# A change to a kernel

A Trainium2 kernel in Tile. Each change is traced through the code before it is run; then its result is given, and at the end why.

## The inputs

From the reference program:

~~~python
D_MODEL = 1024
BATCH = 1
SEQ = 256
DEPTH = 2
DEC_BATCH = 8
DEC_SEQ = 8
PAST_LEN = 256
PAGE_SIZE = 128
D_MIX = D_MODEL
HEAD_DIM = 64
D_ATT = (3 * D_MIX) // 8
D_REC = (3 * D_MIX) // 8
D_CONV = D_MIX - D_ATT - D_REC
N_HEADS_ATT = D_ATT // HEAD_DIM
N_HEADS_REC = D_REC // HEAD_DIM
DILATED_BRANCHES = ((128, 1), (512, 4), (2048, 16))
WIN_MAX = max(w for w, _ in DILATED_BRANCHES)
ROPE_THETA = 10000.0
CONV_WIDTH = 3
D_FF = -(-8 * D_MODEL // (3 * 256)) * 256
D_IN_PROJ = 3 * D_ATT + 4 * D_REC + 3 * D_CONV
Q_BLOCK = 128
REC_CHUNK = 64
NORM_EPS = 1e-6
kernel_name = 'hymba_dilated_hgrn2_shortconv_step'
_drawn_inputs = setup_inputs
def setup_inputs(seed: int = 0) -> dict:
    key = jax.random.key(seed)
    ks = jax.random.split(key, 20)
    wbuf = min(WIN_MAX, PAST_LEN)
    f32 = jnp.float32
    nrm = lambda k, s: jax.random.normal(k, s, f32)
    return {
        'x_prompt': nrm(ks[0], (BATCH, SEQ, D_MODEL)),
        'x_sample': nrm(ks[1], (DEC_BATCH, DEC_SEQ, D_MODEL)),
        'cache_k': nrm(ks[2], (DEPTH, DEC_BATCH, wbuf, N_HEADS_ATT, HEAD_DIM)),
        'cache_v': nrm(ks[3], (DEPTH, DEC_BATCH, wbuf, N_HEADS_ATT, HEAD_DIM)),
        'state_hgrn': 0.5 * nrm(ks[4], (DEPTH, DEC_BATCH, N_HEADS_REC, HEAD_DIM, HEAD_DIM)),
        'state_conv': nrm(ks[5], (DEPTH, DEC_BATCH, CONV_WIDTH - 1, D_CONV)),
        'c_prompt': nrm(ks[6], (BATCH, D_MODEL)),
        'c_sample': nrm(ks[7], (DEC_BATCH, D_MODEL)),
        'w_ada': 0.5 * D_MODEL ** -0.5 * nrm(ks[8], (DEPTH, D_MODEL, 6 * D_MODEL)),
        'b_ada': 0.01 * nrm(ks[9], (DEPTH, 6 * D_MODEL)),
        'w_in': D_MODEL ** -0.5 * nrm(ks[10], (DEPTH, D_MODEL, D_IN_PROJ)),
        'conv_w': CONV_WIDTH ** -0.5 * nrm(ks[11], (DEPTH, CONV_WIDTH, D_CONV)),
        'conv_b': 0.01 * nrm(ks[12], (DEPTH, D_CONV)),
        'hgrn_lb_logits': 0.5 * nrm(ks[13], (DEPTH, D_REC)),
        'hgrn_norm_w': 1.0 + 0.01 * nrm(ks[14], (DEPTH, D_REC)),
        'w_out': D_MIX ** -0.5 * nrm(ks[15], (DEPTH, D_MIX, D_MODEL)),
        'w_ffn_in': D_MODEL ** -0.5 * nrm(ks[16], (DEPTH, D_MODEL, 2 * D_FF)),
        'w_ffn_out': D_FF ** -0.5 * nrm(ks[17], (DEPTH, D_FF, D_MODEL)),
        'final_norm_w': 1.0 + 0.01 * nrm(ks[18], (D_MODEL,)),
    }
def setup_inputs(seed=0):
    import zlib
    import numpy as np
    out = dict(_drawn_inputs(seed))
    spreads = {}
    factors = {}
    for name, (base, spread) in spreads.items():
        noise = np.random.default_rng([zlib.crc32(name.encode()), seed]).standard_normal(out[name].shape)
        drawn = base * np.exp(spread * noise) if base else spread * noise
        out[name] = jnp.asarray(drawn.astype(out[name].dtype))
    for name, factor in factors.items():
        out[name] = (out[name] * factor).astype(out[name].dtype)
    return out
~~~

## The kernel

This version passes the check below. Parts that the changes do not touch are left out, as marked.

~~~python
from contextlib import ExitStack
import numpy as np
import concourse.bass as bass
import concourse.tile as tile
from concourse import mybir
from concourse._compat import with_exitstack
FT = mybir.dt.float32
FR = mybir.dt.float32r
I32 = mybir.dt.int32
AF = mybir.ActivationFunctionType
OP = mybir.AluOpType
AX = mybir.AxisListType
DEPTH, DM, SEQ, NB, DS, PAST = 2, 1024, 256, 8, 8, 256
NS = NB * DS
T = SEQ + NS
KT = DM // 128
HD = 64
DA = 384
DC = 256
NP = 3
DFF = 2816
KF = DFF // 128
DIN = 3 * DA + 4 * DA + 3 * DC
EPS = 1e-6
LEVELS = 7
RING, WSP = 7, 4
SLOT = 1024
QA, KA, VA, QR, FRG, IR, GR, BC, CC, XC = 0, 3, 6, 9, 12, 15, 18, 21, 23, 25
WIN_TILES = [t + i for t, n in ((FRG, 3), (QR, 3), (IR, 3), (KA, 3), (QA, 3), (VA, 3), (GR, 3), (CC, 2), (XC, 2), (BC, 2))
             for i in range(n)]
# ... lines 31 to 37 stand in the diff
    plan = []
    def ada(n):
        for _ in range(n):
            plan.append(next(units))
    for l in range(DEPTH):
        n = len(WIN_TILES)
        if l == 0:
            for b in range(4):
                plan += [("ada0", b, h) for h in range(4)]
                plan += [("w0", b, j) for j in range(2)]
# ... lines 48 to 54 stand in the diff
        for i in range(KT):
            plan.append(("wout", l, i))
# ... lines 57 to 66 stand in the diff
@with_exitstack
def trunk(ctx, tc, A):
    nc = tc.nc
    PS = bass.MemoryType.PSUM
    pinned = {"tensor"}
    class Engine:
        def __init__(self, name):
            self.name, self.engine = name, getattr(nc, name)
        def __getattr__(self, op):
            f = getattr(self.engine, op)
            def call(*args, **kw):
                r = f(*args, **kw)
                if self.name in pinned:
# ... lines 80 to 82 left out
    V, S, G, P, D = (Engine(n) for n in ("vector", "scalar", "gpsimd", "tensor", "sync"))
    consts = ctx.enter_context(tc.tile_pool(name="consts", bufs=1))
    ring = ctx.enter_context(tc.tile_pool(name="ring", bufs=RING))
    wsp = ctx.enter_context(tc.tile_pool(name="wsp", bufs=WSP))
    work = ctx.enter_context(tc.tile_pool(name="work", bufs=2))
    psum = ctx.enter_context(tc.tile_pool(name="psum", bufs=1, space=PS))
    def ps_mm():
        return psum.tile([128, 512], FT, name="mm", tag="mm", bufs=3)
    def ps_s(shape):
        return psum.tile(list(shape), FT, name="s", tag="s", bufs=2)
    def bank_s():
        return ps_s([128, 512])
    def ps_t(shape):
        return psum.tile(list(shape), FT, name="t", tag="t", bufs=2)
    def ps_a(shape):
        return psum.tile(list(shape), FT, name="a", tag="a", bufs=1)
    def tmp(n=T):
        t = work.tile([128, T], FT, name="tmp", tag="tmp", bufs=5)
        return t[:, :n]
    def slot(e):
        kind, l, i = e
        if kind == "wfo":
            k0, n = WFO_PARTS[i % 4]
            o = 128 * (i // 4 * KF + k0)
            return A["wfo"][l, 128 * o:128 * (o + 128 * n)].rearrange("(p n) -> p n", p=128), 128 * n
        if kind == "w0":
            j0, j1 = START[i]
# ... lines 110 to 119 stand in the diff
        i = state["split"]
        assert i < state["load"], i
        raw, n = raws.pop(i), slot(items[i])[1]
        hi = wsp.tile([128, SLOT], FR, name="whi")
        lo = wsp.tile([128, SLOT], FR, name="wlo")
        state["out"] += 1
        S.activation(hi[:, :n], raw[:, :n], AF.Copy)
        ready[i] = (hi, lo)
        state["split"] += 1
        def low():
            V.tensor_tensor(lo[:, :n], raw[:, :n], hi[:, :n], op=OP.subtract)
            state["freed"] += 1
        return low
    def pump():
# ... lines 134 to 144 stand in the diff
                state["load"] += 1
                did = True
            i = state["split"]
            if i < min(state["load"], state["hold"]):
                if items[i][0] in ("ada", "ada0"):
                    state["split"] += 1
                    did = True
                elif state["out"] < WSP:
                    split()()
                    did = True
            if not did:
                return
    def next_kind():
        return items[state["take"]][0] if state["take"] < len(items) else None
    def take_raw():
        pump()
        i = state["take"]
# ... lines 162 to 168 stand in the diff
        while next_kind() in ("ada", "ada0"):
            cluster()
        pump()
        i = state["take"]
        assert items[i][0] == kind, (items[i], kind)
        state["take"] += 1
        return ready.pop(i)
    def free(n=1):
# ... lines 177 to 206 stand in the diff
            cluster()
        flush()
    cT = consts.tile([128, KT, 32], FT, name="cT")
    x = consts.tile([128, KT, T], FT, name="x")
    C = {}
    def split_cols(t, cols):
        c = 0
        for name, n in cols:
            C[name] = t[:, c:c + n]
            c += n
    early_cols = [("ident", 128), ("fold", 36), ("fold0", 18), ("bada", DEPTH * 48), ("logits", 2 * NP)]
    early = consts.tile([128, sum(n for _, n in early_cols)], FT, name="early")
    split_cols(early, early_cols)
    ident, fold, fold0 = C["ident"], C["fold"], C["fold0"]
    bada = C["bada"].rearrange("p (l t) -> p l t", l=DEPTH)
    logits = C["logits"].rearrange("p (l c) -> p l c", l=2)
# ... lines 223 to 234 stand in the diff
            P.matmul(ps[32 * j:32 * j + 32, :], sil[:, k, :], raw[:, 256 * j:256 * j + 256],
                     start=first, stop=last, skip_group_check=True)
        free_raw(e)
        if not last:
            return None
        bank = ada_ps[0]
        def copy():
            sb = tmp(256)
            S.activation(sb, ps, AF.Copy)
            return lambda: end(sb)
        def end(sb):
            fd = fold0 if kind == "ada0" else fold
            n = fd.shape[1]
            pt = bank[:, 256:256 + 2 * n].rearrange("p (j b) -> p j b", b=9)
            for s in range(2):
                P.matmul(pt.rearrange("p (j s) b -> p s j b", s=2)[:, s], sb[:, 128 * s:128 * s + 128],
                         fd.rearrange("p (j b) -> p j b", b=9), start=True, stop=True, skip_group_check=True)
            if kind == "ada0":
                groups = [(0, 2 * u, 0, 1, 0.0), (0, 8 + 2 * u, 1, 2, 1.0)]
            else:
                l, part = ADA_UNITS[u]
                groups = [(l, 8 * part, 0, 4, 1.0 if part in (1, 4) else 0.0)]
            for l, t0, j0, j1, one in groups:
                n = 2 * (j1 - j0)
# ... lines 259 to 268 stand in the diff
        return ends
    ones = consts.tile([128, 128], FT, name="ones")
    V.memset(ones, 1.0)
    bones = consts.tile([128, 128], FT, name="bones")
    V.memset(bones, 0.0)
    for i in (0, 64):
        V.memset(bones[i:i + 64, i:i + 64], 1.0)
    eps = consts.tile([128, 1], FT, name="eps")
    V.memset(eps, EPS)
    junk = consts.tile([128, 1], FT, name="junk")
# ... lines 279 to 282 left out
        (whi, wlo), (xhi, xlo) = w, xs
        P.matmul(out, whi, xhi, start=start, stop=False)
        P.matmul(out, whi, xlo, start=False, stop=False)
        P.matmul(out, wlo, xhi, start=False, stop=stop)
    def mtile(kind, xs, order=None, bank=None, last=False):
        pieces = cut(take(kind), KT)
        ps = (bank or ps_mm)()
# ... lines 290 to 295 left out
    def take3(kind):
        return [cut(take(kind), KT) for _ in range(3)]
# ... lines 298 to 310 left out
    def start():
        begin()
        begin_sum()
        m = Modulation(0, begin_rb(), 0, 8)
        m.us_norm(V, 0, 2)
        def block(b, fold, low):
            fold()
            ka, kb = 2 * b, 2 * b + 1
# ... lines 319 to 327 stand in the diff
            m.us_low(ka, kb + 1)
            low()
            m.scaled(kb)
            m.high(kb)
            m.low(kb)
            split()()
            pump()
        for _ in range(3):
            ada_step()
        fold = ada_step()()
        warm(2)
        block(0, fold, split())
        banks = [ps_mm() for _ in range(3)] + [bank_s(), bank_s(), ps_t([128, 512]), ps_t([128, 512])]
        warm(5, banks[-1])
        for b in range(4):
# ... lines 343 to 345 left out
                pieces += [[(hi[:, c:c + 128], lo[:, c:c + 128]) for c in (256 * j, 256 * j + 128)]
                           for j in range(j1 - j0)]
            todo = []
            for j0, j1 in START:
                for i in range(2):
                    k = 2 * b + i
# ... lines 352 to 358 stand in the diff
                        if n == at[i]:
                            copy = ada_step()
                    if n == at[3]:
                        fold, low = copy(), split()
                    if n == at[4]:
                        block(b + 1, fold, low)
                P.matmul(banks[j][:, :T], w, a, start=k == 0 and x_part == w_part == 0, stop=k == KT - 1 and w_part == 1)
            state["out"] -= 2
            if b == 1:
                lower_bounds()
        state["hold"] = len(items)
        pump()
        return banks
    def hilo(hi, lo, src):
        S.activation(hi, src, AF.Copy)
        V.tensor_tensor(lo, src, hi, op=OP.subtract)
    sums = {}
    def add_square(k):
        if k == 0:
            sums["acc"] = work.tile([128, T], FT, name="sqacc", bufs=1)
            S.activation(sums["acc"], x[:, 0], AF.Square)
        elif k < KT - 1:
            sq = tmp()
            S.activation(sq, x[:, k], AF.Square)
            G.tensor_tensor(sums["acc"], sums["acc"], sq, op=OP.add)
        else:
            table(AF.Abs_reciprocal_sqrt, x[:, KT - 2, 0:1])
            sums["last"] = tmp()
            S.activation(sums["last"], x[:, k], AF.Square)
    def inv_rms(y, ps, width):
        S.activation(y, ps, AF.Abs_reciprocal_sqrt, bias=eps, scale=1.0 / width)
        t = tmp()
        V.scalar_tensor_tensor(t, ps, EPS * width, y, op0=OP.add, op1=OP.mult)
        V.scalar_tensor_tensor(t, t, -0.5 / width, y, op0=OP.mult, op1=OP.mult)
        V.scalar_tensor_tensor(y, t, 1.5, y, op0=OP.add, op1=OP.mult)
    def table(func, dep):
        S.activation(junk, dep, func)
    def per_seq(l, t):
        return mod[l][:, t, 1:9, None].to_broadcast([128, NB, DS])
    def seqs(ap):
        return ap.rearrange("p (b t) -> p b t", b=NB)
    hh = consts.tile([128, KT, T], FR, name="hh")
    hl = consts.tile([128, KT, T], FR, name="hl")
    h = [(hh[:, k], hl[:, k]) for k in range(KT)]
    class Modulation:
        def __init__(self, l, rb, sh, sc):
            self.l, self.rb, self.sh, self.sc, self.ts = l, rb, sh, sc, {}
        def scaled(self, k):
            self.ts[k] = tmp(SEQ)
            V.scalar_tensor_tensor(self.ts[k], x[:, k, :SEQ], mod[self.l][:, self.sc + k, 0:1], self.rb[:, :SEQ],
                                   op0=OP.mult, op1=OP.mult)
        def high(self, k):
            S.activation(hh[:, k, :SEQ], self.ts[k], AF.Identity, bias=mod[self.l][:, self.sh + k, 0:1], scale=1.0)
        def low(self, k):
            V.scalar_tensor_tensor(hl[:, k, :SEQ], self.ts[k], mod[self.l][:, self.sh + k, 0:1], hh[:, k, :SEQ],
                                   op0=OP.add, op1=OP.subtract)
        def us_seq(self, E, src, part, k0, k1, op):
            E.tensor_tensor(us_all[:, k0:k1].rearrange("p k (b t) -> p k b t", b=NB),
                            src[:, k0:k1].rearrange("p k (b t) -> p k b t", b=NB),
                            mod[self.l][:, part + k0:part + k1, 1:9, None].to_broadcast([128, k1 - k0, NB, DS]), op=op)
        def us_scale(self, E, k0, k1, first=False):
            self.us_seq(E, x[:, :, SEQ:] if first else us_all, self.sc, k0, k1, OP.mult)
        def us_shift(self, E, k0, k1):
            self.us_seq(E, us_all, self.sh, k0, k1, OP.add)
        def us_norm(self, E, k0, k1, first=True):
            E.tensor_tensor(us_all[:, k0:k1], x[:, k0:k1, SEQ:] if first else us_all[:, k0:k1],
                            self.rb[:, None, SEQ:].to_broadcast([128, k1 - k0, NS]), op=OP.mult)
        def us_high(self, k0, k1):
            S.activation(hh[:, k0:k1, SEQ:], us_all[:, k0:k1], AF.Copy)
        def us_low(self, k0, k1):
            V.tensor_tensor(hl[:, k0:k1, SEQ:], us_all[:, k0:k1], hh[:, k0:k1, SEQ:], op=OP.subtract)
    us_all = consts.tile([128, KT, NS], FT, name="us_all")
    def norm(finish, l=None, sh=None, sc=None, kind=None):
        pinned.update(("vector", "scalar"))
# ... lines 433 to 439 stand in the diff
        ps = ps_t([128, T])
        P.matmul(ps, ones, sums["acc"], start=True, stop=False)
        P.matmul(ps, ones, sums["last"], start=False, stop=True)
# ... lines 443 to 449 stand in the diff
            m.us_shift(V, 0, 2)
            m.us_high(0, 2)
            m.scaled(1)
            m.low(0)
            m.us_low(0, 2)
            m.high(1)
            m.low(1)
            m.us_norm(G, 2, KT, first=False)
            m.us_shift(G, 2, KT)
            folds = [end() for end in ends]
        free()
        pinned.difference_update(("vector", "scalar"))
        if not kind:
            return m.rb
        def before(k):
            if k > 1:
                m.scaled(k)
# ... lines 467 to 472 left out
            if k == 1:
                for done in folds:
                    done()
            if k == KT - 1:
                table(AF.Silu if kind == "wfi" else AF.Sigmoid, hl[:, k, 0:1].bitcast(FT))
        return group, before
    def residual(l, g, m, ps):
        t = work.tile([128, NS], FT, name="rt")
        V.tensor_tensor(seqs(t), seqs(ps[:, SEQ:T]), per_seq(l, g + m), op=OP.mult)
        V.scalar_tensor_tensor(x[:, m, :SEQ], ps[:, :SEQ], mod[l][:, g + m, 0:1], x[:, m, :SEQ],
                               op0=OP.mult, op1=OP.add)
        V.tensor_tensor(x[:, m, SEQ:], x[:, m, SEQ:], t, op=OP.add)
        add_square(m)
    def warm(n, bank=None):
# ... lines 487 to 494 stand in the diff
        D.dma_start(early, A["early"])
        pump()
        S.activation(sil, cT, AF.Silu)
        table(AF.Abs_reciprocal_sqrt, sil[:, 0, 0:1])
        sums["sq"] = [work.tile([128, T], FT, name="sqacc", bufs=1)] + [tmp() for _ in range(4)]
        sums["sq"] += [wsp.tile([128, SLOT], FR, name="whi")[:, :T].bitcast(FT) for _ in range(3)]
        for k, sq in enumerate(sums["sq"]):
            if k in (2, 4, 6):
                V.tensor_tensor(sq, x[:, k], x[:, k], op=OP.mult)
            else:
                S.activation(sq, x[:, k], AF.Square)
    def begin_sum():
        sums["ps"] = ps_t([128, T])
        for k, sq in enumerate(sums["sq"]):
            P.matmul(sums["ps"], ones, sq, start=k == 0, stop=k == KT - 1)
    def begin_rb():
        rb = work.tile([128, T], FT, name="rstd", bufs=1)
        inv_rms(rb, sums["ps"], DM)
        return rb
    late_cols = [("cos", T), ("sin", T), ("Bp", 384), ("Bs", PAST + 32), ("bmask", NB), ("sel", 64),
                 ("convw", DEPTH * 8), ("normw", DEPTH * NP), ("fnw", KT)]
    late = consts.tile([128, sum(n for _, n in late_cols)], FT, name="late")
    masks = consts.tile([128, LEVELS, 64], I32, name="masks")
    split_cols(late, late_cols)
    cos, sin, Bp, Bs, bmask, fnw = (C[n] for n in ("cos", "sin", "Bp", "Bs", "bmask", "fnw"))
    sel = C["sel"].rearrange("p (h c) -> p h c", h=2)
    convw = C["convw"].rearrange("p (l j i) -> p l j i", l=DEPTH, j=2)
    normw = C["normw"].rearrange("p (l c) -> p l c", l=DEPTH)
    AT = consts.tile([128, 2, 2, NP, 128], FT, name="AT")
    G.memset(AT, 0.0)
    ATs = consts.tile([128, NP, 64], FT, name="ATs")
    G.memset(ATs, 0.0)
# ... lines 527 to 549 left out
    def hgrn(l, mp, q, f, kk, iv, ivs, s0, o, active, done):
        def level(i, Qt, Kt, sample):
            E, O = ps_s([128, 2, NP, 64]), ps_s([128, 2, NP, 64])
# ... lines 553 to 583 left out
        def sample_outputs(so):
            d = ps_t([128, NP, NS])
            for p in range(NP):
                for hp in range(2):
                    P.matmul(d[heads(hp), p, :], ivs[heads(hp), p, :], ATs[heads(hp), p, :], start=p == 0, stop=False,
                             skip_group_check=True)
# ... lines 590 to 617 left out
        V.tensor_tensor(Q, q, f, op=OP.mult)
# ... lines 619 to 623 left out
        for i in range(1, 9):
# ... lines 625 to 627 left out
            elif i == 7:
                E, O = ps_s([128, 2, NP, 64]), ps_s([128, 2, NP, 64])
# ... lines 630 to 635 left out
            else:
                cross = mp.tile([128, 2, NP, 128], FT, name="cross", tag="f", bufs=1)
                E, O = ps_s([128, NP, 128]), ps_s([128, NP, 128])
# ... lines 639 to 689 left out
        def out(d, c, n):
            V.tensor_copy(o[:, :, c:c + n], d)
            S.activation(osq[:, :, c:c + n], d, AF.Square)
# ... lines 693 to 743 left out
        G.tensor_tensor(rot, rot, sin, op=OP.mult)
        V.tensor_tensor(dst, dst, rot, op=OP.add)
# ... lines 746 to 758 left out
    def attention(l, q, k, v, vs, mix, active, softmaxes_done):
        with tc.tile_pool(name=f"att{l}", bufs=2) as mp:
# ... lines 761 to 767 left out
            def scores(i):
                kind, g, p = units[i]
# ... lines 770 to 787 left out
            def flip(i):
                kind, g, p = units[i]
# ... lines 790 to 805 left out
            def values(i):
                kind, g, p = units[i]
# ... lines 808 to 830 left out
            def place(i):
                kind, g, p = units[i]
                if kind == "p":
                    return
                pt = ps_t([128, 128])
                P.transpose(pt, po[i], ident)
                hi, lo = mix[p]
                c = SEQ + 32 * g
# ... lines 839 to 848 left out
            for i in range(n + 4):
# ... lines 850 to 855 left out
                if 0 <= i - 3 < n:
                    while VA + 2 not in active:
                        yield
                    values(i - 3)
                    if i - 3 >= NP:
                        cached(Vc, "Vc", i - 1)
                if i - 4 >= 0:
                    place(i - 4)
                if i == n:
                    softmaxes_done()
# ... lines 866 to 875 stand in the diff
            gs = mp.tile([128, NP, T], FT, name="gs")
            cc = mp.tile([128, 2, T], FT, name="cc")
            v = mp.tile([128, 2, DA], FT, name="v")
            vs = mp.tile([128, DA], FT, name="vs")
            G.memset(vs[64:128], 0.0)
            o = mp.tile([128, NP, T], FT, name="o")
            hstack = ExitStack()
            hpool = hstack.enter_context(tc.tile_pool(name=f"hgrn{l}", bufs=1))
            s0 = hpool.tile([128, NP, NB, 64], FT, name="s0")
            q = hpool.tile([128, NP, T], FT, name="q", tag="Qr", bufs=2)
            f = hpool.tile([128, NP, T], FT, name="f", tag="f", bufs=1)
            kk = hpool.tile([128, NP, T], FT, name="kk", tag="Kr", bufs=2)
            iv = hpool.tile([128, 2, DA], FT, name="iv")
            ivs = hpool.tile([128, NP, 64], FT, name="ivs")
            def later(t, src, dst=None):
                first = t
                while len(first.shape) > 2:
                    first = first[:, 0]
                G.tensor_copy(first[:, 0:1], hl[:, KT - 1, 0:1].bitcast(FT))
                D.dma_start(t if dst is None else dst, src)
            def conv(j):
                w = convw[:, l, j]
                for dst, tap in ((cc[:, j, :SEQ], lambda i: up[:, j, i:i + SEQ]),
                                 (seqs(cc[:, j, SEQ:]), lambda i: us[:, j, :, i:i + DS])):
                    V.tensor_scalar(dst, tap(0), w[:, 0:1], w[:, 3:4], op0=OP.mult, op1=OP.add)
                    for i in (1, 2):
                        V.scalar_tensor_tensor(dst, tap(i), w[:, i:i + 1], dst, op0=OP.mult, op1=OP.add)
            def feature_out(t, ps):
                if FRG <= t < FRG + 3:
                    p = t - FRG
                    S.activation(f[:, p], ps[:, :T], AF.Sigmoid)
                    S.activation(kk[:, p], ps[:, :T], AF.Sigmoid, scale=-1.0)
# ... lines 908 to 914 left out
                elif GR <= t < GR + 3:
                    S.activation(gs[:, t - GR], ps[:, :T], AF.Copy)
                elif IR <= t < IR + 3:
                    token_major(t - IR, ps, iv, iv_samples, iv_done)
                elif VA <= t < VA + 3:
                    token_major(t - VA, ps, v, v_samples, v_done)
                elif CC <= t < CC + 2:
                    S.activation(cc[:, t - CC], ps[:, :T], AF.Copy)
                elif XC <= t < XC + 2:
                    j = t - XC
                    V.tensor_tensor(up[:, j, 2:], cc[:, j, :SEQ], ps[:, :SEQ], op=OP.mult)
                    V.tensor_tensor(us[:, j, :, 2:], seqs(cc[:, j, SEQ:]), seqs(ps[:, SEQ:T]), op=OP.mult)
                    conv(j)
                else:
                    j = t - BC
                    oc = tmp()
                    V.tensor_tensor(oc, cc[:, j], ps[:, :T], op=OP.mult)
                    hilo(*mix[6 + j], oc)
            def gate_rec():
                r = nc.scalar.activation(gs, gs, AF.Silu)
                tc.keep_in_program_order(r)
                for p in range(NP):
                    V.scalar_tensor_tensor(o[:, p], o[:, p], normw[:, l, p:p + 1], gs[:, p], op0=OP.mult, op1=OP.mult)
                    hilo(*mix[3 + p], o[:, p])
            def token_major(p, ps, dst, samples, done):
                a = gs[:, p]
                S.activation(a, ps[:, :T], AF.Copy)
                def turn():
                    pt = ps_t([128, 3, 128])
                    for j in range(2):
                        P.transpose(pt[:, j, :], a[:, 128 * j:128 * j + 128], ident)
                    P.transpose(pt[0:NS, 2, :], a[:, SEQ:], ident)
# ... lines 947 to 953 stand in the diff
            def v_done(p):
                if p == 2:
                    active.add(VA + 2)
                    D.dma_start(A["o_vp"][l], v)
                    D.dma_start(A["o_vs"][l], vs[:NS])
            def iv_samples(p, a):
                for hp in range(2):
                    S.activation(ivs[heads(hp), p, :], a[:, 64 * hp:64 * hp + 64], AF.Copy)
            def v_samples(p, a):
                S.activation(vs[:NS, 128 * p:128 * p + 128], a, AF.Copy)
            if l == 0:
                early_raw["ada0", 1, 0] = s0.rearrange("p a b c -> p (a b c)")[:, :SLOT]
                pinned.update(("vector", "scalar", "sync"))
                first = start()
                pinned.difference_update(("vector", "scalar", "sync"))
                later(late, A["late"])
                later(masks.bitcast(FT), A["masks"], masks)
                later(s0, A["s0"][0])
            else:
                first = mtiles(group, h, before=before)
                later(s0, A["s0"][l])
            later(c0, A["c0"][l])
            G.memset(up[:, :, 0:2], 0.0)
            G.tensor_copy(us[:, :, :, 0:2], c0)
# ... lines 978 to 980 left out
            def hgrn_done():
                hstack.close()
                active.remove("hgrn")
                every[0] = 7
            def add_hgrn():
                every[0] = 6
                count[0] = -6
                active.add("hgrn")
                sides.append(hgrn(l, hpool, q, f, kk, iv, ivs, s0, o, active, hgrn_done))
            if l == 0:
                add_hgrn()
            for t in WIN_TILES[len(first):]:
                if t == VA:
                    D.dma_start(A["o_kT"][l], kR)
                    sides.append(attention(l, qR, kR, v, vs, mix, active, gate_rec))
                feature_out(t, mtile("win", h, bank=bank_s if l and t == QR else None))
                if t == QR + 2:
                    add_hgrn()
            D.dma_start(A["o_cp"][l], up[:, :, SEQ:])
            D.dma_start(A["o_cs"][l], us[:, :, :, DS:])
# ... lines 1001 to 1006 stand in the diff
            group, before = norm(lambda: residual(l, 16, KT - 1, ps), l, 24, 32, "wfi")
        with tc.tile_pool(name=f"ffn{l}", bufs=1) as fp:
# ... lines 1009 to 1015 stand in the diff
                V.tensor_tensor(a, a, pu[:, :T], op=OP.mult)
                hilo(*act[k], a)
            pend = mtiles(group, h, before=before)
            for k in range(KF):
# ... lines 1020 to 1025 stand in the diff
                    k0, n = WFO_PARTS[part]
                    pieces = cut(take("wfo"), n)
                    for k in range(n):
                        mm3(ps[:, :T], pieces[k], act[k0 + k], k0 + k == 0, k0 + k == KF - 1)
                    if m < KT - 1 or part < 3:
# ... lines 1031 to 1049 stand in the diff
    pos = np.concatenate([np.arange(SEQ), PAST + np.tile(np.arange(DS), NB)]).astype(np.float64)
    ang = np.tile(freqs, 4)[:, None] * pos[None, :]
    c = {"cos": np.cos(ang).astype(np.float32), "sin": np.sin(ang).astype(np.float32)}
    c["ident"] = np.eye(128, dtype=np.float32)
    r, n = np.arange(128)[:, None], np.arange(36)[None, :]
    c["fold"] = ((r // 32 == n // 9) & (r % 32 == n % 9)).astype(np.float32)
    n = n[:, :18]
    c["fold0"] = ((r // 64 == n // 9) & (r % 32 == n % 9)).astype(np.float32)
    def bias(d):
        n = np.zeros(d.shape)
        for win, dil in ((128, 1), (512, 4), (2048, 16)):
            n += (d >= 0) & (d <= win) & (d % dil == 0)
        return np.where(n > 0, np.log(np.maximum(n, 1)), -1e30).astype(np.float32)
    i = np.arange(128)[:, None]
    c["Bp"] = np.concatenate([bias(i - np.arange(128)[None, :]), bias(128 + i - np.arange(256)[None, :])], axis=1)
    r, n = np.arange(128), np.arange(32)
    t, j = r % DS, r // 32
    d = np.where(n[None, :] // DS == j[:, None], t[:, None] - n[None, :] % DS, -1)
    bs = np.concatenate([bias(PAST + t[:, None] - np.arange(PAST)[None, :]), bias(d)], axis=1)
    c["Bs"] = bs
    masks = np.zeros((128, LEVELS, 64), np.int32)
    s, t = (np.arange(128) % 64)[:, None], np.arange(64)[None, :]
# ... lines 1072 to 1076 left out
    c["bmask"] = (np.arange(128)[:, None] % 64 // DS == np.arange(NB)[None, :]).astype(np.float32)
    r, c2 = np.arange(128)[:, None, None], np.arange(32)[None, None, :]
    c["sel"] = ((r // 32 == c2 // DS) & (r % 32 == DS * np.arange(2)[None, :, None] + c2 % DS)).astype(np.float32)
# ... lines 1080 to 1083 left out
def _layout(i):
# ... lines 1085 to 1089 left out
    d["cT"] = c.T.reshape(KT, 128, 32).transpose(1, 0, 2)
    wa = f["w_ada"].reshape(DEPTH, KT, 128, 6, 1024)
    d["wada"] = np.stack([wa[l, :, :, p] for l, p in ADA_UNITS])
    a = wa[0, :, :, :2].reshape(4, 2, 128, 2, 4, 256)
    d["wada0"] = a.transpose(4, 0, 2, 3, 1, 5).reshape(4, 4, 128, SLOT)
# ... lines 1095 to 1097 left out
    d["early"] = np.concatenate([d.pop(n).reshape(128, -1) for n in names], axis=1)
    w = f["w_in"].reshape(DEPTH, KT, 128, DIN // 128, 128)
    w0 = w[0][:, :, WIN_TILES[:NSTART]].reshape(4, 2, 128, NSTART, 128).transpose(0, 2, 3, 1, 4).reshape(4, 128, -1)
    d["w0"] = np.zeros((4, 2, 128, SLOT), np.float32)
    for j, (j0, j1) in enumerate(START):
        d["w0"][:, j, :, :256 * (j1 - j0)] = w0[:, :, 256 * j0:256 * j1]
    d["win"] = w[:, :, :, WIN_TILES].transpose(0, 3, 2, 1, 4).reshape(DEPTH, len(WIN_TILES), 128, SLOT)
    d["wout"] = f["w_out"].reshape(DEPTH, KT, 128, KT, 128).transpose(0, 3, 2, 1, 4).reshape(DEPTH, KT, 128, SLOT)
    d["wfi"] = (f["w_ffn_in"].reshape(DEPTH, KT, 128, 2, KF, 128).transpose(0, 4, 3, 2, 1, 5)
                .reshape(DEPTH, 2 * KF, 128, SLOT))
    w = f["w_ffn_out"].reshape(DEPTH, KF, 128, KT, 128)
    d["wfo"] = np.concatenate([w[:, k0:k0 + n, :, m].transpose(0, 2, 1, 3).reshape(DEPTH, -1)
                               for m in range(KT) for k0, n in WFO_PARTS], axis=1)
    ck = f["cache_k"].reshape(DEPTH, 2, 4, PAST, NP, 128)
    d["ck"] = ck.transpose(0, 1, 4, 5, 2, 3)
    cv = f["cache_v"].reshape(DEPTH, 2, 4, 2, 128, NP, 128)
    d["cv"] = cv.transpose(0, 1, 5, 4, 2, 3, 6).reshape(DEPTH, 2, NP, 128, 4, 256)
    a = f["state_hgrn"].reshape(DEPTH, NB, NP, 2, HD, HD).transpose(0, 3, 4, 2, 1, 5)
    d["s0"] = a.reshape(DEPTH, 128, NP, NB, HD)
    d["c0"] = f["state_conv"].reshape(DEPTH, NB, 2, 2, 128).transpose(0, 4, 3, 1, 2)
    cw = np.concatenate([f["conv_w"], f["conv_b"][:, None]], axis=1)
    d["convw"] = cw.reshape(DEPTH, 4, 2, 128).transpose(3, 0, 2, 1)
    d["normw"] = _feat(f["hgrn_norm_w"], NP)
    d["fnw"] = _feat(f["final_norm_w"], KT)
# ... lines 1122 to 1128 stand in the diff
    import concourse.bacc as bacc
    from concourse.bass_utils import run_bass_kernel_spmd
    arrays = _layout(inputs)
    nc = bacc.Bacc("TRN2", target_bir_lowering=False, num_devices=1)
    A = {n: nc.dram_tensor(n, a.shape, mybir.dt.from_np(a.dtype), kind="ExternalInput").ap() for n, a in arrays.items()}
    for n, s in _OUTS.items():
        A[n] = nc.dram_tensor(n, s, FT, kind="ExternalOutput").ap()
# ... lines 1136 to 1142 stand in the diff
    hp = r["o_hp"].transpose(0, 2, 1, 3).reshape(DEPTH, 1, 6, HD, HD)
    hs = r["o_hs"].transpose(0, 3, 2, 1, 4).reshape(DEPTH, NB, 6, HD, HD)
    cp = r["o_cp"].transpose(0, 3, 2, 1).reshape(DEPTH, 1, 2, DC)
    cs = r["o_cs"].transpose(0, 3, 4, 2, 1).reshape(DEPTH, NB, 2, DC)
    c = np.ascontiguousarray
    return (c(y[:SEQ].reshape(1, SEQ, DM)), c(y[SEQ:].reshape(NB, DS, DM)),
            c(k[:, :SEQ].reshape(DEPTH, 1, SEQ, 6, HD)), c(vp), c(hp), c(cp),
            c(k[:, SEQ:].reshape(DEPTH, NB, DS, 6, HD)), c(vs), c(hs), c(cs))
~~~

## The check

Each version is built for the chip and then run in the instruction-level simulator with its race detector on. The run must end, and the outputs must be finite and agree with the reference within bounds. A version can fail by a data race, a semaphore race, a deadlock, NaN or inf, wrong values, a read of memory that it has not written, or a refusal by the build. The simulator fills memory that was never written with NaN and refuses most reads of bytes that still belong to an earlier tile. Tile gives a tile its slot at its first write; tiles of one tag take their slots in the order in which the code first writes them, while other ready work may be reordered; a deadlock over slots is found when the kernel is built. The race detector takes semaphore waits and drains, with what follows from them, as order. Queue order serves between TensorE's matmuls and transposes, except in the row-tile case below; on another engine it does not order a compute instruction's write after an earlier compute instruction's read, whatever the distance. It also counts as data races, when nothing orders them, two engines on one PSUM bank and 32-partition quadrant, reads included; two matmuls from different row tiles of one tiling mode into one bank and quadrant; and two Pool instructions in which different Q7 cores both read or both write the same 16 partitions, the cores being counted from each operand's start partition. A wait on an engine's compute instruction covers its earlier compute instructions. Most reads of SBUF or PSUM bytes last written under another tensor's name are refused, padding included.

## Change 1, to the kernel above

~~~diff
--- before.py
+++ after.py
@@ -31,7 +31,7 @@
 WFO_PARTS = ((0, 6), (6, 5), (11, 6), (17, 5))
 START = ((0, 4), (4, 7))
 NSTART = 7
-FILL = (2, 6)
+FILL = {("wfi", 0): (2, 12), ("win", 1): (2, 12), ("wfi", 1): (2, 6)}
 ADA_UNITS = [(0, 2), (0, 4), (0, 3), (0, 5), (1, 1), (1, 0), (1, 2), (1, 4), (1, 3), (1, 5)]
 def _plan():
     units = iter([("ada", u, h) for u in range(len(ADA_UNITS)) for h in range(KT)])
@@ -48,7 +48,7 @@
             steps = {i: 2 for i in range(n - 20, n, 2)}
             ada(2)
         else:
-            steps = {2: sum(FILL), **{i: 2 for i in range(5, 21, 2)}}
+            steps = {2: sum(FILL["win", l]), **{i: 2 for i in range(5, 15, 2)}}
         for i in range(NSTART if l == 0 else 0, n):
             plan.append(("win", l, i))
             ada(steps.get(i, 0))
@@ -57,10 +57,9 @@
             ada({3: 2}.get(i, 0) if l == 0 else 0)
         for i in range(2 * KF):
             plan.append(("wfi", l, i))
-            ada(sum(FILL) if i == 2 else {8: 4, 24: 4, 40: 2}.get(i, 0) if l == 0 else 0)
+            ada(sum(FILL["wfi", l]) if i == 2 else {8: 2, 20: 4, 34: 4}.get(i, 0) if l == 0 else 0)
         for i in range(4 * KT):
             plan.append(("wfo", l, i))
-            ada({8: 4, 20: 2}.get(i, 0) if l == 0 else 0)
     rest = list(units)
     assert not rest, len(rest)
     return plan
@@ -110,10 +109,9 @@
             return A["w0"][l, i][:, :256 * (j1 - j0)], 256 * (j1 - j0)
         return A[{"ada": "wada", "ada0": "wada0"}.get(kind, kind)][l, i], SLOT
     items = _plan()
+    spared = set()
     state = {"hold": 0, "load": 0, "split": 0, "take": 0, "freed": 0, "out": 0}
-    raws, ready, early_raw = {}, {}, {}
-    mh = consts.tile([128, KT, T], FR, name="mh")
-    ml = consts.tile([128, KT, T], FR, name="ml")
+    raws, ready, early_raw, spare = {}, {}, {}, []
     def split():
         while items[state["split"]][0] in ("ada", "ada0"):
             state["split"] += 1
@@ -134,11 +132,16 @@
         while True:
             did = False
             i = state["load"]
-            if i < len(items) and (i - state["freed"] < RING or items[i] in early_raw):
+            if i < len(items) and (i - state["freed"] < RING or items[i] in early_raw
+                                    or items[i][0] == "ada" and spare):
                 src, n = slot(items[i])
                 if items[i] in early_raw:
                     state["freed"] += 1
                     raws[i] = early_raw.pop(items[i])
+                elif items[i][0] == "ada" and spare:
+                    spared.add(items[i])
+                    state["freed"] += 1
+                    raws[i] = spare.pop()
                 else:
                     raws[i] = ring.tile([128, SLOT], FT, name="raw")
                 D.dma_start(raws[i][:, :n], src)
@@ -162,7 +165,7 @@
         state["take"] += 1
         return items[i], raws.pop(i)
     def free_raw(e):
-        if e != ("ada0", 1, 0):
+        if e != ("ada0", 1, 0) and e not in spared:
             state["freed"] += 1
         pump()
     def take(kind):
@@ -177,30 +180,32 @@
         state["out"] -= n
         pump()
     sides, off, every, count, done = [], [], [6], [0], [0]
-    def put_off(f):
-        off.append((done[0], f))
-    def flush(wait=0):
-        while off and done[0] - off[0][0] >= wait:
-            off.pop(0)[1]()
+    def put_off(f, wait):
+        off.append((done[0] + wait, f))
+    def flush(all=True):
+        due = [e for e in off if all or e[0] <= done[0]]
+        for e in due:
+            off.remove(e)
+            e[1]()
     def cluster():
         side = count[0] >= 3
         if side:
             count[0] = 0
-        flush(3)
+        flush(False)
         if sides and side:
             try:
                 next(sides[0])
             except StopIteration:
                 sides.pop(0)
         for end in run_ada(4):
-            put_off(end())
+            put_off(end(), 6)
     def step(n=1):
         count[0] += n
         done[0] += n
         if sides and count[0] >= every[0]:
             cluster()
         elif not sides:
-            flush(3)
+            flush(False)
     def finish_sides():
         while sides:
             count[0] = 3
@@ -223,12 +228,13 @@
     sil = consts.tile([128, KT, 32], FT, name="sil")
     mod = [consts.tile([128, 48, 9], FT, name=f"mod{l}") for l in range(DEPTH)]
     ada_ps = {}
-    def ada_step():
+    def ada_step(bank=None):
         e, raw = take_raw()
         kind, u, h = e
         first, last = h == 0, h == (3 if kind == "ada0" else KT - 1)
         if first:
-            ada_ps[0] = ps_a([128, 512])
+            flush()
+            ada_ps[0] = bank() if bank else ps_a([128, 512])
         ps = ada_ps[0][:, :256]
         for j in range(4):
             k = 2 * h + j % 2 if kind == "ada0" else h
@@ -259,10 +265,10 @@
                 bb = bada[:, l, t0:t0 + n, None].to_broadcast([128, n, 9])
                 V.scalar_tensor_tensor(mod[l][:, t0:t0 + n, :], pt[:, 2 * j0:2 * j1], one, bb, op0=OP.add, op1=OP.add)
         return copy
-    def run_ada(n=99):
+    def run_ada(n=99, bank=None):
         ends = []
         while n and next_kind() in ("ada", "ada0"):
-            end = ada_step()
+            end = ada_step(bank)
             if end:
                 ends.append(end)
             n -= 1
@@ -319,9 +325,9 @@
             E = V if b == 0 else G
             if b == 0:
                 m.us_norm(G, 2, KT)
+            m.scaled(ka)
             m.us_scale(E, ka, kb + 1)
             m.us_shift(E, ka, kb + 1)
-            m.scaled(ka)
             m.high(ka)
             m.us_high(ka, kb + 1)
             m.low(ka)
@@ -352,7 +358,7 @@
                     for x_part, w_part in ((0, 0), (1, 0), (0, 1)):
                         todo += [(j, k, pieces[j][i][w_part], h[k][x_part], x_part, w_part) for j in range(j0, j1)]
             if b < 3:
-                at = (2, 4, 12, 12, 20) if b else (8, 14, 18, 22, 30)
+                at = (4, 4, 20, 20, 30) if b else (8, 8, 22, 22, 32)
             for n, (j, k, w, a, x_part, w_part) in enumerate(todo):
                 if b < 3:
                     for i in range(4):
@@ -433,7 +439,7 @@
         flush()
         group = take3(kind) if kind else None
         finish()
-        ends = run_ada(FILL[0])
+        ends = run_ada(FILL[kind, l][0], bank_s)
         m = Modulation(l, None, sh, sc)
         if kind:
             m.us_scale(G, 0, KT, first=True)
@@ -443,7 +449,7 @@
         m.rb = work.tile([128, T], FT, name="rstd", bufs=1)
         inv_rms(m.rb, ps, DM)
         if kind:
-            ends += run_ada(FILL[1])
+            ends += run_ada(FILL[kind, l][1])
             m.us_norm(V, 0, 2, first=False)
             m.scaled(0)
             m.high(0)
@@ -487,8 +493,43 @@
         ps = bank if bank is not None else ps_t([128, 128])
         for _ in range(n):
             P.matmul(ps[:, :128], ones, ones, start=True, stop=True, skip_group_check=True)
+    def last_tile(l, m, ps):
+        pinned.update(("vector", "scalar", "sync"))
+        parts = ((0, SEQ), (SEQ, T))
+        sq, t = tmp(), work.tile([128, NS], FT, name="rt")
+        rb = work.tile([128, T], FT, name="rstd", bufs=1)
+        sum_ps = ps_t([128, T])
+        P.matmul(sum_ps, ones, sums["acc"], start=True, stop=False, skip_group_check=True)
+        table(AF.Abs_reciprocal_sqrt, x[:, m - 1, 0:1])
+        V.scalar_tensor_tensor(x[:, m, :SEQ], ps[:, :SEQ], mod[l][:, 40 + m, 0:1], x[:, m, :SEQ],
+                               op0=OP.mult, op1=OP.add)
+        V.tensor_tensor(seqs(t), seqs(ps[:, SEQ:T]), per_seq(l, 40 + m), op=OP.mult)
+        V.tensor_tensor(x[:, m, SEQ:], x[:, m, SEQ:], t, op=OP.add)
+        for a, b in parts:
+            S.activation(sq[:, a:b], x[:, m, a:b], AF.Square)
+            P.matmul(sum_ps[:, a:b], ones, sq[:, a:b], start=False, stop=True, skip_group_check=True)
+        for a, b in parts:
+            S.activation(rb[:, a:b], sum_ps[:, a:b], AF.Abs_reciprocal_sqrt, bias=eps, scale=1.0 / DM)
+        S.activation(x[:, m], x[:, m], AF.Copy, scale=fnw[:, m:m + 1])
+        def newton(a, b):
+            n = tmp()[:, a:b]
+            V.scalar_tensor_tensor(n, sum_ps[:, a:b], EPS * DM, rb[:, a:b], op0=OP.add, op1=OP.mult)
+            V.scalar_tensor_tensor(n, n, -0.5 / DM, rb[:, a:b], op0=OP.mult, op1=OP.mult)
+            V.scalar_tensor_tensor(rb[:, a:b], n, 1.5, rb[:, a:b], op0=OP.add, op1=OP.mult)
+        def out(E, name, y, k0, k1, a, b):
+            V.tensor_tensor(y[:, k0:k1], x[:, k0:k1, a:b], rb[:, None, a:b].to_broadcast([128, k1 - k0, b - a]),
+                            op=OP.mult)
+            E.dma_start(A[name][:, k0:k1], y[:, k0:k1])
+        newton(0, SEQ)
+        out(D, "o_yp", x[:, :, :SEQ], 0, 2, 0, SEQ)
+        out(S, "o_yp", x[:, :, :SEQ], 2, 4, 0, SEQ)
+        newton(SEQ, T)
+        out(D, "o_ys", us_all, 0, KT, SEQ, T)
+        out(S, "o_yp", x[:, :, :SEQ], 4, 6, 0, SEQ)
+        out(D, "o_yp", x[:, :, :SEQ], 6, KT, 0, SEQ)
+        pinned.difference_update(("vector", "scalar", "sync"))
     def begin():
-        warm(9)
+        warm(11)
         D.dma_start(cT, A["cT"])
         for i in (0, 4):
             D.dma_start(x[:, i:i + 4], A["xT"][:, i:i + 4])
@@ -866,10 +907,13 @@
                 yield
     active = set()
     for l in range(DEPTH):
-        with tc.tile_pool(name=f"mix{l}", bufs=1) as mp:
+        with ExitStack() as mstack:
+            mp = mstack.enter_context(tc.tile_pool(name=f"mix{l}", bufs=1))
             up = mp.tile([128, 2, SEQ + 2], FT, name="up")
             us = mp.tile([128, 2, NB, DS + 2], FT, name="us")
             c0 = mp.tile([128, 2, NB, 2], FT, name="c0")
+            mh = mp.tile([128, KT, T], FR, name="mh")
+            ml = mp.tile([128, KT, T], FR, name="ml")
             mix = [(mh[:, k], ml[:, k]) for k in range(KT)]
             qR = mp.tile([128, NP, T], FT, name="qR")
             kR = mp.tile([128, NP, T], FT, name="kR")
@@ -947,7 +991,7 @@
                     S.activation(dst[:, :, 128 * p:128 * p + 128], pt[:, 0:2], AF.Copy)
                     samples(p, pt[0:NS, 2, :])
                     done(p)
-                put_off(turn)
+                put_off(turn, 8)
             def iv_done(p):
                 if p == 2:
                     active.add(IR + 2)
@@ -1001,6 +1045,8 @@
             order = [6, 7, 3, 4, 5, 0, 1, 2]
             for m, ps in enumerate(mtiles(take3("wout"), mix, order, before=lambda k: finish_sides() if k == 0 else None)):
                 residual(l, 16, m, ps)
+            xp = mstack.enter_context(tc.tile_pool(name=f"spare{l}", bufs=1))
+            spare.extend(xp.tile([128, SLOT], FT, name=f"raw{i}") for i in range(6 if l == 0 else 2))
             for m in range(3, KT - 1):
                 residual(l, 16, m, mtile("wout", mix, order))
             ps = mtile("wout", mix, order, last=True)
@@ -1009,7 +1055,6 @@
             ah = fp.tile([128, KF, T], FR, name="ah")
             al = fp.tile([128, KF, T], FR, name="al")
             act = [(ah[:, k], al[:, k]) for k in range(KF)]
-            ys = fp.tile([128, 3, T], FT, name="ys")
             def gated(k, pg, pu):
                 a = tmp()
                 S.activation(a, pg[:, :T], AF.Silu)
@@ -1020,6 +1065,8 @@
                 while len(pend) < 2:
                     pend.append(mtile("wfi", h, bank=bank_s if k == 1 else None))
                 gated(k, pend.pop(0), pend.pop(0))
+            if l < DEPTH - 1:
+                spare.extend(fp.tile([128, SLOT], FT, name=f"raw{i}") for i in range(5))
             for m in range(KT):
                 ps = ps_mm()
                 for part in range(4):
@@ -1031,19 +1078,12 @@
                         free()
                 if m < KT - 1:
                     residual(l, 40, m, ps)
-                    if l == DEPTH - 1 and m >= 4:
-                        S.activation(ys[:, m - 4], x[:, m], AF.Copy, scale=fnw[:, m:m + 1])
+                    if l == DEPTH - 1:
+                        S.activation(x[:, m], x[:, m], AF.Copy, scale=fnw[:, m:m + 1])
                 elif l < DEPTH - 1:
                     group, before = norm(lambda: residual(l, 40, m, ps), l + 1, 0, 8, "win")
                 else:
-                    rb = norm(lambda: residual(l, 40, m, ps))
-                    for k in (0, 1, 2, 3, 7):
-                        y = tmp()
-                        V.scalar_tensor_tensor(y, x[:, k], fnw[:, k:k + 1], rb, op0=OP.mult, op1=OP.mult)
-                        if k == 0:
-                            G.tensor_tensor(ys, ys, rb[:, None, :].to_broadcast([128, 3, T]), op=OP.mult)
-                        D.dma_start(A["o_y"][:, k], y)
-                    D.dma_start(A["o_y"][:, 4:7], ys)
+                    last_tile(l, m, ps)
 def _constants():
     half = HD // 2
     freqs = (10000.0 ** (-np.arange(half, dtype=np.float64) / half))
@@ -1122,7 +1162,7 @@
     names = ("cos", "sin", "Bp", "Bs", "bmask", "sel", "convw", "normw", "fnw")
     d["late"] = np.concatenate([d.pop(n).reshape(128, -1) for n in names], axis=1)
     return {k: np.ascontiguousarray(v) for k, v in d.items()}
-_OUTS = {"o_y": (128, KT, T), "o_kT": (DEPTH, 128, NP, T), "o_vp": (DEPTH, 128, 2, DA), "o_vs": (DEPTH, 64, DA),
+_OUTS = {"o_yp": (128, KT, SEQ), "o_ys": (128, KT, NS), "o_kT": (DEPTH, 128, NP, T), "o_vp": (DEPTH, 128, 2, DA), "o_vs": (DEPTH, 64, DA),
          "o_hp": (DEPTH, 128, NP, HD), "o_hs": (DEPTH, 128, NP, NB, HD), "o_cp": (DEPTH, 128, 2, 2),
          "o_cs": (DEPTH, 128, 2, NB, 2)}
 def kernel(**inputs):
@@ -1136,7 +1176,7 @@
     with tile.TileContext(nc, schedule_with_timeline_sim=True) as tc:
         trunk(tc, A)
     r = run_bass_kernel_spmd(nc, [arrays], core_ids=[0]).results[0]
-    y = r["o_y"].transpose(1, 0, 2).reshape(DM, T).T
+    y = np.concatenate([r["o_yp"], r["o_ys"]], axis=2).transpose(1, 0, 2).reshape(DM, T).T
     k = r["o_kT"].transpose(0, 3, 2, 1).reshape(DEPTH, T, 6, HD)
     vp = r["o_vp"].transpose(0, 2, 1, 3).reshape(DEPTH, 1, SEQ, 6, HD)
     vs = r["o_vs"].reshape(DEPTH, NB, DS, 6, HD)
~~~

### Trace

1. Hunks in order.
- `FILL` becomes a dict by (kind, layer). `_plan` changes its ada counts in win 1 and wfi, and drops those in wfo.
- `mh`, `ml` leave `consts`; `spared` and `spare` are added.
- `pump` and `free_raw` give ada items a spare tile when one exists.
- `put_off`/`flush` carry a wait per entry (6 for ada folds, 8 for `turn`).
- `ada_step(bank)` flushes at a unit's first step and may use `bank_s` (tag "s"). `norm` indexes `FILL[kind, l]`.
- `start`: `m.scaled(ka)` moves up and the `at` indices change.
- New `last_tile`; `warm(11)`.
- `mp` goes on an ExitStack and gains `mh`, `ml`; a `spare{l}` pool holds 6 or 2 tiles; `fp` loses `ys` and gains 5 tiles in layer 0.
- `o_y` splits into `o_yp` and `o_ys`.

2. Does the plan still use exactly 80 ada items (10 units × 8)? Layer 0 win: `ada(2)` plus 10 × 2 = 22; wout i=3 adds 2, giving 24. Wfi 0: 14 + 2 + 4 + 4 = 24, giving 48. Win 1: 14 + 5 × 2 = 24, giving 72. Wfi 1: 8, giving 80. `assert not rest` holds.

3. Is each modulation part ready when read? The 24 items by wout cover (0,2), (0,4), (0,3), which the wfi 0 norm needs (parts 4 and 3). Wfi 0 covers (0,5), (1,1), (1,0): part 5 for the wfo residual and parts 1, 0 for the win 1 norm. Win 1 covers (1,2), (1,4), (1,3); wfi 1 covers (1,5). `norm` calls `flush()` first, so folds put off before it are emitted. Every read has its write earlier in the code.

4. Can the single "a" bank deadlock? A unit's fold writes and reads its old bank, so it must be emitted before the next "a" bank is first written, since TensorE is pinned.
- Wfi 0 norm: `run_ada(2, bank_s)` does unit 3 h0–1 in an "s" bank; `run_ada(12)` does h2–7, then unit 4 h0–5 in "a". Unit 3's fold comes later, in `before(1)`, but in another bank.
- Unit 4 ends at wfi 8 with a put-off fold. Unit 5 starts at wfi 20, where `flush()` precedes `ps_a`.
- Win 1: unit 6 in "s", unit 7 in "a", ending after tile 5; unit 8 starts after tile 7 and flushes first.
- Can one `run_ada(4)` cross units, so that the copy is not yet queued? Unit ends fall at the ends of plan segments (24 after wout; 8, 34 in wfi; 5, 13 in win 1), and `next_kind()` stops the run there. Layer 0's win and wout segments are of 2, and 8 is a multiple of 2. No crossing outside `norm`.
`bank = ada_ps[0]` and `ps` are locals of the step, so later reassignment does not move the closure.

5. Are two "s" banks enough? In wfi the sides are finished by `finish_sides`; unit 3's bank is folded in `before(1)` of the first group, before `bank=bank_s if k == 1`. In win 1 the fold likewise precedes the tile at `QR` and `add_hgrn`. At most two are live.

6. Do the longer waits let `gs[:, p]` be overwritten before `turn` reads it? `turn` transposes `a = gs[:, p]`; VA's slice p is overwritten by GR's three tiles later. The calls of `step` inside a tile are left out, but `every` is 6 or 7 steps, and the printed `step(n=1)` adds to the same counter. If a tile is eight pieces, three tiles make 24 steps, and a turn due at 8 goes out by about 15. This rests on left-out lines, so some doubt stays; IR's slices are reused only nine tiles later. Could `finish_sides` spin while `VA + 2 not in active`, as `done` stands still there? Nine tiles follow VA, so that turn is already out.

7. Does a spare outlive its pool? Layer 0: six tiles at wout 3. Ahead lie wout 3, ada 2, wout 4–7, wfi 0–2, ada 14. With at most four splits freed ahead and `RING` 7, loading has reached relative index 11 at most, so one of the 14 is already loaded and 13 remain. `pump` prefers `spare`, so all six are popped, and the norm's 2 + 12 steps, inside the `with`, read all. Layer 1: wout 3–7, wfi 0–2, then 8 ada; at most three loaded, five remain for two tiles. In `fp`, five tiles are made before wfo; the next 14 ada are consumed in the win 1 norm inside the same block. No closed tile stays in the list.

8. Does the ring count stay true? A spare load does `freed += 1` with `load += 1`, and `free_raw` skips members of `spared`; keys ("ada", u, h) are unique. `take_raw` pumps first: six spares plus the ring stay ahead of the 14 steps.

9. Space. `mh`, `ml` are 2 × 10240 bytes; the mixing phase is unchanged (consts −20480, mp +20480). The ffn phase is −20480 − 3840 + 20480. The spare pool takes 24576 bytes once `hgrn` and attention pools have closed; hgrn's printed tiles alone are 6144 + 7680 + 3840 + 7680 + 3072 + 768 = 29184. It fits.

10. `start`. `todo` has 24 + 18 = 42 entries, so indices up to 32 are met. Equal indices run `ada_step` twice in `range(4)`, giving four steps per unit; `copy` comes from the last, before `n == at[3]` is tested. The fold is in `block(b + 1)`, before the next unit's first step. `m.scaled(ka)` reads only x, mod and rb, all written earlier.

11. `last_tile` values. `acc` holds squares of tiles 0–6, each taken in `add_square` before the in-place `fnw` scaling. The first matmul (`start=True`) covers all 320 columns; the two slices use `start=False`, and by the Trainium skill's PSUM page they add where the bits are set. Tile 7 is scaled only after its squares. `newton` repeats `inv_rms` with one PSUM input. `o_ys` goes through `us_all`, all 8 × 64 columns; the `o_yp` pieces 0–2, 2–4, 4–6, 6–8 are complete, and the host concatenation restores 320.

12. `last_tile` order. ScalarE and VectorE both read `sum_ps`, and TensorE writes its columns by parts. The second slice matmul is emitted before either activation, and every access is to one PSUM tile, whose same-bank pairs across engines are serialised by Tile. DMAs read x slices disjoint from the later V writes. `S.dma_start` is a plain HWDGE copy, legal on that queue. The `rb` parts are disjoint. Is the last piece left unfreed? No item follows, so nothing waits on it.

13. Pool reuse: `mix1` tiles overlay `fp0`, whose last readers are emitted before its close; `mh` and `ml` are written by `hilo` before wout reads them.

14. Weighing: no fault was found. The riskiest new access is the ada load into a spare tile whose pool soon closes; it is closed by `ends += run_ada(FILL[kind, l][1])` inside the `with`. The remaining doubt is the left-out step lines. The forecast is that the version passes.

Verdict before the run: it passes the check (chance of passing: 82 in 100).

### Result

The version passed the check.

## Why change 1 passed

A near version deadlocked:

~~~text
DeadlockException: Deadlock detected!
Tile a_2851 (needed by I-2852, InstMatmult from kernel.py::77) is waiting for a slot of tag 'a' (without tag= or offset=, a tile's tag is its name) of pool 'psum' (bufs=1); all of that tag's slots are held by a_2804.
Tile raw_2862 (needed by I-2863, InstDMACopy from kernel.py::77) is waiting for a slot of tag 'raw' (without tag= or offset=, a tile's tag is its name) of pool 'ring' (bufs=7); all of that tag's slots are held by raw_2645, raw_2651, raw_2687, raw_2725, raw_2763, raw_2809, raw_2856.
[cut]
~~~

From that version to this one:

~~~diff
--- before.py
+++ after.py
@@ -58,5 +58,5 @@
         for i in range(2 * KF):
             plan.append(("wfi", l, i))
-            ada(sum(FILL["wfi", l]) if i == 2 else {8: 4, 24: 4, 40: 2}.get(i, 0) if l == 0 else 0)
+            ada(sum(FILL["wfi", l]) if i == 2 else {8: 2, 20: 4, 34: 4}.get(i, 0) if l == 0 else 0)
         for i in range(4 * KT):
             plan.append(("wfo", l, i))
@@ -229,5 +229,5 @@
     mod = [consts.tile([128, 48, 9], FT, name=f"mod{l}") for l in range(DEPTH)]
     ada_ps = {}
-    def ada_step():
+    def ada_step(bank=None):
         e, raw = take_raw()
         kind, u, h = e
@@ -235,5 +235,5 @@
         if first:
             flush()
-            ada_ps[0] = ps_a([128, 512])
+            ada_ps[0] = bank() if bank else ps_a([128, 512])
         ps = ada_ps[0][:, :256]
         for j in range(4):
@@ -266,8 +266,8 @@
                 V.scalar_tensor_tensor(mod[l][:, t0:t0 + n, :], pt[:, 2 * j0:2 * j1], one, bb, op0=OP.add, op1=OP.add)
         return copy
-    def run_ada(n=99):
+    def run_ada(n=99, bank=None):
         ends = []
         while n and next_kind() in ("ada", "ada0"):
-            end = ada_step()
+            end = ada_step(bank)
             if end:
                 ends.append(end)
@@ -440,5 +440,5 @@
         group = take3(kind) if kind else None
         finish()
-        ends = run_ada(FILL[kind, l][0])
+        ends = run_ada(FILL[kind, l][0], bank_s)
         m = Modulation(l, None, sh, sc)
         if kind:
~~~

The riskiest place is the fill of two modulation units inside `norm`. Tag "a" has `bufs=1`, and TensorE is pinned to code order. 24 ada items go before wfi 0, so its fill of 2 + 12 covers unit 3 and h0–h5 of unit 4. Unit 3's `copy` and fold run only after both fills: `folds = [end() for end in ends]` runs the copy, `before(1)` the fold.

`ends = run_ada(FILL[kind, l][0], bank_s)` keeps this right. Unit 3 opens in tag "s", and unit 4 opens in "a" from the second `run_ada`.

The near version put both in "a". Unit 4's first matmul therefore needed the slot that unit 3's later copy and fold still had to use. The `flush()` before `ps_a` could not help, since that end sat in `ends`, not `off`. The message fits: a_2851 waits for a_2804. Raw_2862 waits too, with all seven ring slots held. The site is the wfi 0 fill: win 1's 2 + 12 has the same shape but comes later in the pinned order.

The schedule matters too. The near version's `8: 4` takes ada items 39–42, so one `run_ada(4)` ends unit 4 and opens unit 5 before `put_off`. `8: 2` ends exactly at item 40. That second stall alone was not run. The rule comes from the code and the message.

On a chip. No chip run of this version is shown, and a pass in the simulator leaves that open.

The trace in hindsight. The forecast was right. Step 4 decided it: unit 3 in "s", unit 4 in "a", and no later `run_ada(4)` crossing a unit. Step 6 rested on the left-out calls of `step`, as it says, and step 5's claim that at most two "s" banks are live was argued briefly. The pass settles both for this build. Step 14 named the spare-tile load as the riskiest access, whereas the near version broke on the bank that step 4 had closed.

To carry over. When a fill grows past one accumulation unit, find where each unit's bank is last read and check that this comes, in code order, before the next first write under a tag with `bufs=1`. Check too that no single run of steps ends one unit and opens the next under the same tag with `bufs=1` before the deferred end is queued.
